# Attention scores from an unpadded query tile: row-half matmuls into two PSUM banks, with the bias, sinks and probability order rearranged to match

A Trainium2 kernel in raw Bass, reviewed for correctness before it was run.

## The reference

~~~python
import jax, jax.numpy as jnp
from jax import lax
import numpy as np
D_MODEL = 2048
BATCH = 1
SEQ = 256
DEPTH = 1
DEC_BATCH = 1
DEC_SEQ = 64
PAST_LEN = 128
CHUNK = 64
WINDOW = 128
WIN_CHUNKS = WINDOW // CHUNK
HEAD_DIM = 64
ATTN_WIDTH = D_MODEL // 2
N_Q_HEADS = ATTN_WIDTH // HEAD_DIM
N_KV_HEADS = N_Q_HEADS // 4
GQA_GROUP = N_Q_HEADS // N_KV_HEADS
KV_WIDTH = N_KV_HEADS * HEAD_DIM
POOL_WINDOWS = (2, 4, 8, 16)
N_POOL_GROUPS = len(POOL_WINDOWS)
POOL_WIDTH = D_MODEL - ATTN_WIDTH
POOL_GROUP_WIDTH = POOL_WIDTH // N_POOL_GROUPS
POOL_HIST = max(POOL_WINDOWS) - 1
D_FF = 4 * D_MODEL
PLE_DIM = 256
IN_WIDTH = ATTN_WIDTH + 2 * KV_WIDTH + POOL_WIDTH + 2 * D_MODEL
NORM_EPS = 1e-6
MASK_VALUE = -1e30
kernel_name = "chunk_causal_swa_sink_pool_hybrid_step"
def rmsnorm(x, g):
    xf = x.astype(jnp.float32)
    xf = xf * lax.rsqrt(jnp.mean(xf * xf, axis=-1, keepdims=True) + NORM_EPS)
    return (xf * g.astype(jnp.float32)).astype(x.dtype)
def alibi_slopes():
    h = np.arange(1, N_Q_HEADS + 1, dtype=np.float32)
    slopes = np.power(np.float32(2.0), -8.0 * h / N_Q_HEADS).astype(np.float32)
    return jnp.asarray(slopes).reshape(N_KV_HEADS, GQA_GROUP)
def block_attn(q, k, v, q_pos, k_pos, sinks):
    s = jnp.einsum('bnqkgd,bnskd->bnkgqs', q, k).astype(jnp.float32) * (HEAD_DIM ** -0.5)
    dist = jnp.abs(q_pos[:, :, None] - k_pos[:, None, :]).astype(jnp.float32)
    s = s - alibi_slopes()[None, None, :, :, None, None] * dist[None, :, None, None]
    qc = q_pos // CHUNK
    kc = k_pos // CHUNK
    valid = ((k_pos[:, None, :] >= 0)
             & (kc[:, None, :] <= qc[:, :, None])
             & (kc[:, None, :] > qc[:, :, None] - WIN_CHUNKS))
    s = jnp.where(valid[None, :, None, None], s, MASK_VALUE)
    sink = jnp.broadcast_to(sinks.astype(jnp.float32).reshape(N_KV_HEADS, GQA_GROUP)[None, None, :, :, None, None],
                            s.shape[:-1] + (1,))
    probs = jax.nn.softmax(jnp.concatenate([s, sink], axis=-1), axis=-1)[..., :-1]
    return jnp.einsum('bnkgqs,bnskd->bnqkgd', probs.astype(v.dtype), v)
def window_attention(q, k, v, hist_k, hist_v, sinks):
    bsz, L = q.shape[0], q.shape[1]
    if hist_k is None:
        nc = L // CHUNK
        qb = q.reshape(bsz, nc, CHUNK, N_KV_HEADS, GQA_GROUP, HEAD_DIM)
        kc = k.reshape(bsz, nc, CHUNK, N_KV_HEADS, HEAD_DIM)
        vc = v.reshape(bsz, nc, CHUNK, N_KV_HEADS, HEAD_DIM)
        pad = jnp.zeros_like(kc[:, :1])
        kb = jnp.concatenate([jnp.concatenate([pad, kc[:, :-1]], axis=1), kc], axis=2)
        vb = jnp.concatenate([jnp.concatenate([pad, vc[:, :-1]], axis=1), vc], axis=2)
        q_pos = jnp.arange(L, dtype=jnp.int32).reshape(nc, CHUNK)
        k_pos = jnp.concatenate([q_pos - CHUNK, q_pos], axis=1)
        new_k, new_v = k[:, -WINDOW:], v[:, -WINDOW:]
    else:
        qb = q.reshape(bsz, 1, L, N_KV_HEADS, GQA_GROUP, HEAD_DIM)
        k_all = jnp.concatenate([hist_k, k], axis=1)
        v_all = jnp.concatenate([hist_v, v], axis=1)
        kb, vb = k_all[:, None], v_all[:, None]
        q_pos = (PAST_LEN + jnp.arange(L, dtype=jnp.int32))[None]
        k_pos = jnp.concatenate([PAST_LEN - WINDOW + jnp.arange(WINDOW, dtype=jnp.int32),
                                 q_pos[0]])[None]
        new_k, new_v = k_all[:, -WINDOW:], v_all[:, -WINDOW:]
    out = block_attn(qb, kb, vb, q_pos, k_pos, sinks)
    return out.reshape(bsz, L, ATTN_WIDTH), new_k, new_v
def pool_mix(u, hist, pos0):
    L = u.shape[1]
    xp = jnp.concatenate([hist, u], axis=1).astype(jnp.float32)
    cs = jnp.concatenate([jnp.zeros_like(xp[:, :1]), jnp.cumsum(xp, axis=1)], axis=1)
    pos = pos0 + jnp.arange(L, dtype=jnp.int32)
    parts = []
    for g, w in enumerate(POOL_WINDOWS):
        sl = slice(g * POOL_GROUP_WIDTH, (g + 1) * POOL_GROUP_WIDTH)
        total = cs[:, POOL_HIST + 1:, sl] - cs[:, POOL_HIST + 1 - w:POOL_HIST + 1 - w + L, sl]
        cnt = jnp.minimum(w, pos + 1).astype(jnp.float32)
        parts.append(total / cnt[None, :, None])
    mean = jnp.concatenate(parts, axis=-1)
    return (mean - u.astype(jnp.float32)).astype(u.dtype)
def trunk_layer(h, p, hist_k, hist_v, hist_u, pos0, lw):
    bsz, L, _ = h.shape
    n1 = rmsnorm(h, lw['g_mix'])
    z = n1 @ lw['w_in']
    o = np.cumsum([0, ATTN_WIDTH, KV_WIDTH, KV_WIDTH, POOL_WIDTH, D_MODEL, D_MODEL])
    q = z[..., o[0]:o[1]].reshape(bsz, L, N_Q_HEADS, HEAD_DIM)
    k = z[..., o[1]:o[2]].reshape(bsz, L, N_KV_HEADS, HEAD_DIM)
    v = z[..., o[2]:o[3]].reshape(bsz, L, N_KV_HEADS, HEAD_DIM)
    u = z[..., o[3]:o[4]]
    g_a = z[..., o[4]:o[5]]
    g_b = z[..., o[5]:o[6]]
    a, new_k, new_v = window_attention(q, k, v, hist_k, hist_v, lw['sinks'])
    a = a @ lw['w_branch_a']
    if hist_u is None:
        hist_u = jnp.zeros((bsz, POOL_HIST, POOL_WIDTH), u.dtype)
        new_u = u[:, -POOL_HIST:]
    else:
        new_u = jnp.concatenate([hist_u, u], axis=1)[:, -POOL_HIST:]
    d = pool_mix(u, hist_u, pos0).reshape(bsz, L, N_POOL_GROUPS, POOL_GROUP_WIDTH)
    d = jnp.einsum('blgc,gce->blge', d, lw['pool_group_w']).reshape(bsz, L, POOL_WIDTH)
    b = (d * lw['pool_scale']) @ lw['w_branch_b']
    m = jax.nn.sigmoid(g_a) * a + jax.nn.sigmoid(g_b) * b
    h = h + m @ lw['w_out']
    hid = rmsnorm(h, lw['g_mlp']) @ lw['w_up']
    h = h + jnp.square(jax.nn.relu(hid)) @ lw['w_down']
    gate = jax.nn.sigmoid(rmsnorm(h, lw['g_ple']) @ lw['w_ple_gate'])
    e = rmsnorm((p @ lw['w_ple_proj']).astype(h.dtype), lw['g_ple_post'])
    h = h + gate * e
    return h, new_k, new_v, new_u
def setup_inputs(seed: int = 0) -> dict:
    key = jax.random.key(seed)
    ks = jax.random.split(key, 24)
    nrm = lambda k, shape, s=1.0: (jax.random.normal(k, shape, jnp.float32) * s)
    gain = lambda k, shape: 1.0 + 0.1 * jax.random.normal(k, shape, jnp.float32)
    return {
        'x_prompt': nrm(ks[0], (BATCH, SEQ, D_MODEL)),
        'x_sample': nrm(ks[1], (DEC_BATCH, DEC_SEQ, D_MODEL)),
        'cache_k': nrm(ks[2], (DEPTH, DEC_BATCH, WINDOW, N_KV_HEADS, HEAD_DIM)),
        'cache_v': nrm(ks[3], (DEPTH, DEC_BATCH, WINDOW, N_KV_HEADS, HEAD_DIM)),
        'state_pool': nrm(ks[4], (DEPTH, DEC_BATCH, POOL_HIST, POOL_WIDTH)),
        'p_prompt': nrm(ks[5], (DEPTH, BATCH, SEQ, PLE_DIM)),
        'p_sample': nrm(ks[6], (DEPTH, DEC_BATCH, DEC_SEQ, PLE_DIM)),
        'g_mix': gain(ks[7], (DEPTH, D_MODEL)),
        'w_in': nrm(ks[8], (DEPTH, D_MODEL, IN_WIDTH), D_MODEL ** -0.5),
        'attn_sinks': nrm(ks[9], (DEPTH, N_Q_HEADS), 0.5),
        'w_branch_a': nrm(ks[10], (DEPTH, ATTN_WIDTH, D_MODEL), ATTN_WIDTH ** -0.5),
        'pool_group_w': nrm(ks[11], (DEPTH, N_POOL_GROUPS, POOL_GROUP_WIDTH, POOL_GROUP_WIDTH), POOL_GROUP_WIDTH ** -0.5),
        'pool_scale': gain(ks[12], (DEPTH, POOL_WIDTH)),
        'w_branch_b': nrm(ks[13], (DEPTH, POOL_WIDTH, D_MODEL), POOL_WIDTH ** -0.5),
        'w_out': nrm(ks[14], (DEPTH, D_MODEL, D_MODEL), D_MODEL ** -0.5),
        'g_mlp': gain(ks[15], (DEPTH, D_MODEL)),
        'w_up': nrm(ks[16], (DEPTH, D_MODEL, D_FF), D_MODEL ** -0.5),
        'w_down': nrm(ks[17], (DEPTH, D_FF, D_MODEL), D_FF ** -0.5),
        'g_ple': gain(ks[18], (DEPTH, D_MODEL)),
        'w_ple_gate': nrm(ks[19], (DEPTH, D_MODEL, D_MODEL), D_MODEL ** -0.5),
        'w_ple_proj': nrm(ks[20], (DEPTH, PLE_DIM, D_MODEL), PLE_DIM ** -0.5),
        'g_ple_post': gain(ks[21], (DEPTH, D_MODEL)),
        'g_final': gain(ks[22], (D_MODEL,)),
    }
def reference(x_prompt, x_sample, cache_k, cache_v, state_pool, p_prompt, p_sample,
              g_mix, w_in, attn_sinks, w_branch_a, pool_group_w, pool_scale, w_branch_b,
              w_out, g_mlp, w_up, w_down, g_ple, w_ple_gate, w_ple_proj, g_ple_post, g_final):
    hp, hs = x_prompt, x_sample
    kp_l, vp_l, up_l, ksl, vsl, usl = [], [], [], [], [], []
    for i in range(DEPTH):
        lw = {'g_mix': g_mix[i], 'w_in': w_in[i], 'sinks': attn_sinks[i],
              'w_branch_a': w_branch_a[i], 'pool_group_w': pool_group_w[i],
              'pool_scale': pool_scale[i], 'w_branch_b': w_branch_b[i], 'w_out': w_out[i],
              'g_mlp': g_mlp[i], 'w_up': w_up[i], 'w_down': w_down[i], 'g_ple': g_ple[i],
              'w_ple_gate': w_ple_gate[i], 'w_ple_proj': w_ple_proj[i], 'g_ple_post': g_ple_post[i]}
        hp, kp, vp, up = trunk_layer(hp, p_prompt[i], None, None, None, 0, lw)
        hs, kk, vv, uu = trunk_layer(hs, p_sample[i], cache_k[i], cache_v[i], state_pool[i], PAST_LEN, lw)
        kp_l.append(kp); vp_l.append(vp); up_l.append(up)
        ksl.append(kk); vsl.append(vv); usl.append(uu)
    y_prompt = rmsnorm(hp, g_final)
    y_sample = rmsnorm(hs, g_final)
    new_k_prompt = jnp.stack(kp_l, 0)
    new_v_prompt = jnp.stack(vp_l, 0)
    new_pool_prompt = jnp.stack(up_l, 0)
    new_k_sample = jnp.stack(ksl, 0)
    new_v_sample = jnp.stack(vsl, 0)
    new_pool_sample = jnp.stack(usl, 0)
    return (y_prompt, y_sample, new_k_prompt, new_v_prompt, new_pool_prompt,
            new_k_sample, new_v_sample, new_pool_sample)
_drawn_inputs = setup_inputs
def setup_inputs(seed=0):
    import zlib
    import numpy as np
    out = dict(_drawn_inputs(seed))
    spreads = {}
    factors = {'attn_sinks': 8.0, 'g_ple': 4.642}
    for name, (base, spread) in spreads.items():
        noise = np.random.default_rng([zlib.crc32(name.encode()), seed]).standard_normal(out[name].shape)
        drawn = base * np.exp(spread * noise) if base else spread * noise
        out[name] = __import__('jax').numpy.asarray(drawn.astype(out[name].dtype))
    for name, factor in factors.items():
        out[name] = (out[name] * factor).astype(out[name].dtype)
    return out
~~~

## The kernel before

This version passed the check below.

Parts that the change does not touch are left out, as marked.

~~~python
from contextlib import ExitStack, contextmanager
import concourse.bass as bass
from concourse import mybir
ALU = mybir.AluOpType
ACT = mybir.ActivationFunctionType
AX = mybir.AxisListType
F32 = mybir.dt.float32
F32R = mybir.dt.float32r
P = 128
D = 2048
SEQ, DEC = 256, 64
T = DEC + SEQ
CHUNK = 64
HD = 64
NH, NKV = 16, 4
FF = 4 * D
PLE = 256
POOL_W = (16, 8, 4, 2)
HIST = max(POOL_W) - 1
EPS = 1e-6
MASK = -1e30
KD = D // P
KA = KD // 2
KP = PLE // P
NPAIR = NKV * HD // P
QPP = KA // NPAIR
FB = 4
KF = FF // P // FB
TILES = 16
UNIT = TILES * P
HALF = UNIT // 2
RAW = 4
SPLIT = 4
BANKS = 4
AHEAD = 2
SPLIT_AFTER = (6, 12)
U_KV = 0
U_Q = U_KV + 2 * NPAIR
U_U = U_Q + KA
U_POOL = U_U + KA
U_MIX = U_POOL + 1
MIX = 6
U_OUT = U_MIX + KA * MIX
U_P0 = U_OUT + KD
U_MLP = U_P0 + 1
U_P1 = U_MLP + (FB - 1) * 2 * KF
U_LAST = U_P1 + 1
U_GATE = U_LAST + 2 * KF
UNITS = U_GATE + KD
C_U = U_U
C_POOL = U_POOL
C_MIX = C_POOL + KA
C_OUT = C_MIX + KA * 8
C_P0 = C_OUT + KD
C_MLP = C_P0 + KD // 2
C_P1 = C_MLP + (FB - 1) * 2 * KF
C_LAST = C_P1 + KD // 2
C_GATE = C_LAST + 2 * KF
assert RAW == 4 and not any(c % BANKS for c in (C_U, C_POOL, C_MIX, C_OUT, C_P0, C_MLP, C_P1, C_LAST, C_GATE))
KX = 3 * CHUNK + SEQ
NB = T // CHUNK
KEYS = 2 * CHUNK
def window(b):
    return 0 if b == 0 else CHUNK * (b + 1)
PL = 2 * HIST + T
PL_S, PL_P = HIST, 2 * HIST + DEC
GROUPS = [(b, p) for p in range(NPAIR) for b in range(NB)]
NG = len(GROUPS)
STEPS = NG + 3
U_STEP = U_Q + QPP
assert U_STEP + STEPS - 1 == U_POOL
DOUBLINGS = [POOL_W[c * P * len(POOL_W) // (KA * P)].bit_length() - 1 for c in range(KA)]
DOUBLED = [sum(DOUBLINGS[:c + 1]) for c in range(KA)]
# ... lines 74 to 77 left out
LAST_BLOCKS = (0, P, T - P)
LAST_NEW = (0, P, 2 * P)
NL = len(LAST_BLOCKS)
Y_PARTS = ((0, 2), (2, 6), (6, 11), (11, KD))
# ... lines 82 to 86 left out
def encoder_step(nc, x, cache_k, cache_v, hist, p_in, weights, gains, post_scale, sinks, alibi,
                 inv_count, ident_in, y, kv_prompt, kv_sample, pool_out):
    ctx = ExitStack()
    with ctx:
        def sb(name, cols, dt=F32, on=ctx):
            return on.enter_context(nc.sbuf_tensor(name, [P, cols], dt))
        def psum(name):
            return ctx.enter_context(nc.psum_tensor(name, [P, 512], F32))
        def sem(name):
            return ctx.enter_context(nc.semaphore(name))
# ... lines 97 to 103 left out
        with ExitStack() as early:
            d_hi, d_lo = sb("d_hi", KA * T, F32R, early), sb("d_lo", KA * T, F32R, early)
            vt = sb("vt", NB * NPAIR * P, F32, early)
            bias = sb("bias", KA * KEYS, F32, early)
            prob = sb("prob", 3 * QPP * KEYS, F32, early)
            prob_t = sb("prob_t", 2 * QPP * P, F32, early)
            odd_sum = prob_t[:, 0:T]
            mx, neg, rs, es, rec = (sb(n, NG * QPP, F32, early) for n in ("mx", "neg", "rs", "es", "rec"))
        xb_hi, xb_lo = sb("xb_hi", KD * T, F32R), sb("xb_lo", KD * T, F32R)
        with ExitStack() as early:
            a_hi, a_lo = sb("a_hi", KA * T, F32R, early), sb("a_lo", KA * T, F32R, early)
            with ExitStack() as earlier:
                q = sb("q", 2 * KA * T, F32, earlier)
            b_hi, b_lo = sb("b_hi", KA * T, F32R, early), sb("b_lo", KA * T, F32R, early)
        e = sb("e", KD * T)
        p_raw = sb("p_raw", KP * T)
        p_hi, p_lo = sb("p_hi", KP * T, F32R), sb("p_lo", KP * T, F32R)
        e_sq = sb("e_sq", T)
        diag = sb("diag", NL * P)
        last_var, last_r = sb("last_var", NL), sb("last_r", NL)
        sb("unused", 4 * KA * T - KD * T - 3 * KP * T - T - NL * (P + 2))
        with ExitStack() as early:
            pline = sb("pline", 2 * PL, F32, early)
            pacc = sb("pacc", 2 * PL, F32, early)
            pfix = sb("pfix", HIST, F32, early)
            icnt = sb("icnt", len(POOL_W) * HIST, F32, early)
            hst = sb("hst", KA * HIST, F32, early)
            tail = sb("tail", KA * 2 * HIST, F32, early)
        sg = sb("sg", 4 * T)
        ple = sb("ple", T)
        re = sb("re", T)
        tv = sb("tv", 2 * T)
        sq = sb("sq", 2 * T)
        sumsq, esum = sb("sumsq", T), sb("esum", T)
        r = sb("r", T)
        ones, ident = sb("ones", P), sb("ident", P)
        g_all = sb("g_all", 5 * KD)
        G_MIX, G_MLP, G_PLE, G_POST, G_FIN = range(5)
        pscale = sb("pscale", KA)
        sink = sb("sink", KA)
        def gain(g, c):
            return g_all[:, bass.ds(g * KD + c, 1)]
        def tt(c):
            return bass.ds(c * T, T)
        def duo(t, parity):
            return t[:, parity * T:(parity + 1) * T]
        def x_square(c):
            return duo(tv if c & 2 else sq, c % 2)
        acc = [psum(f"acc{i}") for i in range(BANKS)]
        s_ps, t_ps, o_ps, m_ps = psum("s_ps"), psum("t_ps"), psum("o_ps"), psum("m_ps")
        sums = (m_ps, s_ps)
        raw_in = [sem(f"raw_in{i}") for i in range(RAW)]
        hi_done = sem("hi_done")
        lo_done = sem("lo_done")
        used = sem("used")
        full = sem("full")
        taken = sem("taken")
        first_in = [sem(f"first_in{u}") for u in range(AHEAD)]
        x_in = [sem(f"x_in{i}") for i in range(4)]
        gains_in, const_in = sem("gains_in"), sem("const_in")
        kv_cache = sem("kv_cache")
        h_in = sem("h_in")
        p_loaded = sem("p_loaded")
        out_small = sem("out_small")
        y_out = sem("y_out")
        fill = sem("fill")
        xh, xl = sem("xh"), sem("xl")
        xs = sem("xs")
        xadd, xodd = sem("xadd"), sem("xodd")
        n_mm = sem("n_mm")
        n_var = sem("n_var")
        n_first = sem("n_first")
        n_std = sem("n_std")
        n_r = sem("n_r")
        v_tr, v_copy = sem("v_tr"), sem("v_copy")
        q_zero = sem("q_zero")
        line_a = sem("line_a")
        line_s = sem("line_s")
        dbl = sem("dbl")
        p_d = sem("p_d")
        ph, pl = sem("ph"), sem("pl")
        bh = sem("bh")
        at_qk = sem("at_qk")
        at_s = sem("at_s")
        at_c = sem("at_c")
        at_m = sem("at_m")
        at_e = sem("at_e")
        at_r = sem("at_r")
# ... lines 192 to 198 left out
        fh, fl = sem("fh"), sem("fl")
        fs, fa = sem("fs"), sem("fa")
        hc = sem("hc")
        zero = sem("zero")
        eh, el = sem("eh"), sem("el")
        e_s, e_add = sem("e_s"), sem("e_add")
        uh, ul = sem("uh"), sem("ul")
        gs = sem("gs")
        gv = sem("gv")
        diag_done = sem("diag_done")
        spread = sem("spread")
        yv = sem("yv")
        CONSTS = 16 * 6
        block = ctx.enter_context(nc.Block())
        @block.sync
        def _(sp):
            def load(u, slot):
                nc.sync.dma_start(raw[:, slot * UNIT:(slot + 1) * UNIT],
                                  weights[bass.ds(u * P, P), :]).then_inc(raw_in[slot], 16)
            def load_half(u, half, done):
                cols = half * HALF
                nc.sync.dma_start(raw[:, u * UNIT + cols:u * UNIT + cols + HALF],
                                  weights[u * P:(u + 1) * P, cols:cols + HALF]).then_inc(done, 16)
            def load_x(i):
                part = slice(i * 4 * T, (i + 1) * 4 * T)
                nc.sync.dma_start(h[:, part], x[:, part]).then_inc(x_in[i], 16)
            nc.sync.dma_start(g_all[:, :], gains).then_inc(gains_in, 16)
            load_half(0, 0, first_in[0])
            load_x(0)
            load_x(1)
            load_half(0, 1, raw_in[0])
            load_x(2)
            load_x(3)
            load_half(1, 0, first_in[1])
            load_half(1, 1, raw_in[1])
            load(2, 2)
            for dst, src in ((pscale, post_scale), (sink, sinks), (icnt, inv_count), (ident, ident_in),
                             (hst, hist), (bias, alibi)):
                nc.sync.dma_start(dst[:, :], src).then_inc(const_in, 16)
            load(3, 3)
            with fours(sp, RAW, UNITS - UNITS % RAW) as u:
                for s in range(RAW):
                    sp.wait_ge(lo_done, 2 * u + (2 * s - 2 * RAW + 2))
                    load(u + s, s)
            for u in range(UNITS - UNITS % RAW, UNITS):
                sp.wait_ge(lo_done, 2 * (u - RAW) + 2)
                load(u, u % RAW)
        @block.gpsimd
        def _(pool):
            nc.gpsimd.memset(odd_sum, 0.0).then_inc(xodd, 1)
            for n in range(KD // 2):
                pool.wait_ge(xs, 2 * n + 2)
                pool.wait_ge(xodd, n + 1)
                nc.gpsimd.tensor_tensor(odd_sum, odd_sum, x_square(2 * n + 1), ALU.add).then_inc(xodd, 1)
            nc.gpsimd.memset(q[:, :], 0.0).then_inc(q_zero, 1)
            def probabilities(g):
                pool.wait_ge(at_r, g + 1)
                pg = prob[:, (g % 3) * QPP * KEYS:(g % 3 + 1) * QPP * KEYS].rearrange("p (c k) -> p c k", c=QPP)
                of = rec[:, g * QPP:(g + 1) * QPP].unsqueeze(2).broadcast_to([P, QPP, KEYS])
                nc.gpsimd.tensor_tensor(pg, pg, of, ALU.mult).then_inc(at_p, 1)
            for g in range(U_U - U_STEP - 1):
                probabilities(g)
            n = 0
            for c in range(KA):
                src = pline[:, (c % 2) * PL:(c % 2 + 1) * PL]
                pool.wait_ge(line_a, c + 1)
                pool.wait_ge(taken, C_U + c + 1)
                for k in range(DOUBLINGS[c]):
                    s = 1 << k
                    if k == 0 and c >= 2:
                        pool.wait_ge(p_d, 2 * c - 2)
                    if k == 1 and c:
                        pool.wait_ge(p_d, 2 * c)
                    dst = pacc[:, (n % 2) * PL:(n % 2 + 1) * PL]
                    if n:
                        pool.wait_ge(dbl, n)
                    nc.gpsimd.tensor_tensor(dst[:, 2 * s - 1:PL], src[:, 2 * s - 1:PL], src[:, s - 1:PL - s],
                                            ALU.add).then_inc(dbl, 1)
                    n += 1
                    src = dst
                if U_U - U_STEP - 1 + c < NG:
                    probabilities(U_U - U_STEP - 1 + c)
            for c in range(KD):
                pool.wait_ge(taken, (C_P0 if c < KD // 2 else C_P1 - KD // 2) + c + 1)
                if c:
                    pool.wait_ge(e_add, c)
                nc.gpsimd.tensor_tensor(e_sq[:, :], e[:, tt(c)], e[:, tt(c)], ALU.mult).then_inc(e_s, 1)
                pool.wait_ge(e_s, c + 1)
                nc.gpsimd.tensor_tensor(esum[:, :], esum[:, :], e_sq[:, :], ALU.add).then_inc(e_add, 1)
        @block.tensor
        def _(pe):
            def unit(u, parity, chunk, bank, depth, x_hi, x_lo, moving=None, ready=None, inner=False):
                for t in range(TILES):
                    o, k = divmod(t, depth)
                    half = t // 8
                    if t % 8 == 0:
                        pe.wait_ge(lo_done, 2 * u + (half + 1))
                    if k == 0 and not (isinstance(chunk, int) and chunk + o < BANKS):
                        pe.wait_ge(taken, chunk + (o - BANKS + 1))
                    if ready:
                        ready(o, k)
# ... lines 300 to 306 left out
                    if t % 8 == 7:
                        mm.then_inc(used, 1)
                    elif inner and k == depth - 1:
                        mm.then_inc(full, 1)
            def partition_sum(n, *sources):
                if n >= 2:
                    pe.wait_ge(n_var, n - 1)
                for i, src in enumerate(sources):
                    mm = nc.tensor.matmul(sums[n % 2][:, 0:T], ones[:, :], src,
                                          start=i == 0, stop=i == len(sources) - 1)
                mm.then_inc(n_mm, 1)
            def step(i):
                if 0 <= i - 3 < NG:
                    g = i - 3
                    b, p = GROUPS[g]
                    pe.wait_ge(at_tc, g + 1)
                    if g:
                        pe.wait_ge(at_l, g)
                    src = prob_t[:, (g % 2) * QPP * P:(g % 2 + 1) * QPP * P].rearrange(
                        "k (c s t) -> k c s t", c=QPP, s=2)
                    for side in range(2):
                        at = (b * NPAIR + p) * P + side * HD
                        out = o_ps[side * HD:(side + 1) * HD, 0:QPP * CHUNK].rearrange("d (c t) -> d c t", c=QPP)
                        mm = nc.tensor.matmul(out, vt[:, at:at + HD], src[:, :, side, :], start=True, stop=True)
                    mm.then_inc(at_o, 1)
                if 0 <= i - 2 < NG:
                    g = i - 2
                    pe.wait_ge(at_p, g + 1)
                    if g:
                        pe.wait_ge(at_tc, g)
                    for c in range(QPP):
                        at = ((g % 3) * QPP + c) * KEYS
                        mm = nc.tensor.transpose(t_ps[:, c * P:(c + 1) * P], prob[:, at:at + KEYS], ident[:, :])
                    mm.then_inc(at_t, 1)
                if i < NG:
                    b, p = GROUPS[i]
                    if i:
                        pe.wait_ge(at_s, i)
                    else:
                        pe.wait_ge(v_copy, 3)
                    if b == 0:
                        pe.wait_ge(taken, U_Q + (p + 1) * QPP)
                    kc = p * KX + window(b)
                    for c in range(QPP):
                        qc = ((p * QPP + c) * NB + b) * P
                        mm = nc.tensor.matmul(s_ps[:, c * KEYS:(c + 1) * KEYS], q[:, qc:qc + P],
                                              kx[:, kc:kc + KEYS], start=True, stop=True)
                    mm.then_inc(at_qk, 1)
            for u in range(U_KV, U_STEP):
                unit(u, u % 2, u, u % BANKS, KD, xa_hi, xa_lo,
                     ready=(lambda o, k: pe.wait_ge(xl, k + 1)) if u == 0 else None)
                if u == 2:
                    pe.wait_ge(xadd, KD // 2)
                    pe.wait_ge(xodd, KD // 2 + 1)
                    partition_sum(0, sumsq[:, :], odd_sum)
            pe.wait_ge(taken, U_Q)
            pe.wait_ge(kv_cache, 32)
            pe.wait_ge(const_in, CONSTS)
            for n in range(NB * NPAIR):
                b, p = divmod(n, NPAIR)
# ... lines 367 to 369 left out
                if n % 4 == 3 or n == NB * NPAIR - 1:
                    mm.then_inc(v_tr, 1)
            for u in range(U_STEP, U_POOL):
                unit(u, u % 2, u, u % BANKS, KD, xa_hi, xa_lo)
                step(u - U_STEP)
            unit(U_POOL, U_POOL % 2, C_POOL, 0, 2, d_hi, d_lo, moving=lambda o, k: o // 2 * 2 + k,
                 ready=lambda o, k: pe.wait_ge(pl, o // 2 * 2 + k + 1), inner=True)
            step(STEPS - 1)
            with pe.Fori(0, KA // 2, 1) as j:
# ... lines 379 to 389 left out
            def embed(u, chunk):
                unit(u, u % 2, chunk, 0, KP, p_hi, p_lo, moving=lambda o, k: k,
                     ready=lambda o, k: pe.wait_ge(el, k + 1), inner=True)
            embed(U_P0, C_P0)
            pe.wait_ge(fa, 2 + KD)
# ... lines 395 to 424 left out
            for i, at in enumerate(LAST_BLOCKS):
                mm = nc.tensor.matmul(m_ps[:, i:i + 1], sumsq[:, at:at + P], ones[:, 0:1], start=True, stop=True)
            mm.then_inc(n_mm, 1)
            pe.wait_ge(fs, 3 * KD)
            for i, at in enumerate(LAST_BLOCKS):
                last = (KD - 1) % 2 * T + at
                mm = nc.tensor.matmul(t_ps[:, i:i + 1], sq[:, last:last + P], ones[:, 0:1], start=True, stop=True)
            mm.then_inc(n_mm, 1)
            for i, at in enumerate(LAST_BLOCKS):
                pe.wait_ge(diag_done, i + 1)
                new = LAST_NEW[i]
                mm = nc.tensor.matmul(s_ps[:, new:at + P], ones[:, :], diag[:, i * P + new - at:(i + 1) * P],
                                      start=True, stop=True)
            mm.then_inc(spread, 1)
        @block.scalar
        def _(act):
            def split(u, at, halves=range(2)):
                slot = at % RAW
                for half in halves:
# ... lines 444 to 448 left out
                    if not (isinstance(u, int) and u < AHEAD):
                        act.wait_ge(used, 2 * u + (half - SPLIT + 1))
                    dst = (2 * (at % 2) + half) * HALF
                    src = slot * UNIT + half * HALF
# ... lines 453 to 472 left out
            for c in range(KD):
                if c >= 4:
                    act.wait_ge(*((xodd, c // 2) if c % 2 else (xadd, c // 2 - 1)))
                nc.scalar.activation(x_square(c), h[:, tt(c)], ACT.Square).then_inc(xs, 1)
                if c in SPLIT_AFTER:
# ... lines 478 to 484 left out
            for u in range(2, U_STEP):
                ahead(u, u)
            act.wait_ge(taken, U_Q)
            act.wait_ge(kv_cache, 32)
            for n, line in enumerate((kx, vx)):
                lv = line.rearrange("p (n k) -> p n k", n=NPAIR)
                for dst, cols in ((kv_sample, lv[:, :, 0:KEYS]), (kv_prompt, lv[:, :, KX - KEYS:KX])):
                    nc.scalar.dma_start(dst[n].rearrange("(n p) k -> p n k", p=P), cols).then_inc(out_small, 16)
            for n, bank in enumerate((s_ps, t_ps, o_ps)):
                act.wait_ge(v_tr, n + 1)
                m = min(4, NB * NPAIR - 4 * n) * P
                nc.scalar.activation(vt[:, 4 * n * P:4 * n * P + m], bank[:, 0:m], ACT.Copy).then_inc(v_copy, 1)
            def step(i):
                if 0 <= i - 3 < NG:
# ... lines 499 to 559 left out
            with act.Fori(0, KA // 2, 1) as jj:
                for g in range(2):
                    at = U_MIX + g * MIX
                    u, j = jj * (2 * MIX) + at, jj * 2 + g
                    for s in range(4):
                        ahead(u + s, at + s)
                        act.wait_ge(taken, j * 8 + (C_MIX + s + 1))
                        nc.scalar.activation(sg[:, tt(s)], sg[:, tt(s)], ACT.Sigmoid).then_inc(ms, 1)
                    ahead(u + 4, at + 4)
# ... lines 569 to 578 left out
            def out_chunks(first, end):
                with fours(act, first, end) as i:
                    for s in range(4):
                        ahead(i + (U_OUT + s), U_OUT + s)
                        act.wait_ge(taken, i + (C_OUT + s + 1))
                        finish(i + s, i + s, G_MLP, xa_hi, s % 2)
            out_chunks(0, KD - 4)
# ... lines 586 to 591 left out
            def up(u0, c0, n, at):
                with fours(act, 0, KF) as i:
                    for s in range(4):
                        ahead(i + u0 + s, at + s)
                        act.wait_ge(taken, i + c0 + (s + 1))
                        act.wait_ge(ul, i + n + (s + 1))
                        nc.scalar.activation(duo(sq, s % 2), duo(tv, s % 2), ACT.Square)
# ... lines 599 to 608 left out
            def last_down(first, end):
                with fours(act, first, end) as i:
                    for s in range(4):
                        ahead(i + (U_LAST + KF + s), U_LAST + KF + s)
                        act.wait_ge(taken, i + (C_LAST + KF + s + 1))
                        finish(i + (KD + s), i + s, G_PLE, xa_hi, s % 2)
            last_down(0, 4)
# ... lines 616 to 619 left out
            def gate(n, parity):
                act.wait_ge(taken, n + (C_GATE + 1))
                nc.scalar.activation(duo(tv, parity), duo(tv, parity), ACT.Sigmoid).then_inc(gs, 1)
                if isinstance(n, int) and n == KD - 1:
# ... lines 624 to 645 left out
        def _(dve):
            def split(u, at, halves=range(2)):
                for half in halves:
                    dve.wait_ge(hi_done, 2 * u + (half + 1))
                    dst = (2 * (at % 2) + half) * HALF
                    src = (at % RAW) * UNIT + half * HALF
                    nc.vector.tensor_tensor(w_lo[:, dst:dst + HALF], raw[:, src:src + HALF],
                                            w_hi[:, dst:dst + HALF], ALU.subtract).then_inc(lo_done, 1)
            def ahead(u, at, halves=range(2)):
                split(u + AHEAD, at + AHEAD, halves)
# ... lines 656 to 670 left out
            def newton(n, var, out, cols=T):
                v, f = var[:, 0:cols], out[:, 0:cols]
                dve.wait_ge(n_r, 4 * n + 1)
                nc.vector.tensor_tensor(v, v, f, ALU.mult).then_inc(n_r, 1)
                dve.wait_ge(n_r, 4 * n + 2)
                nc.vector.scalar_tensor_tensor(out=v, in0=v, scalar=-0.5, in1=f,
                                               op0=ALU.mult, op1=ALU.mult).then_inc(n_r, 1)
                dve.wait_ge(n_r, 4 * n + 3)
                nc.vector.scalar_tensor_tensor(out=f, in0=v, scalar=1.5, in1=f,
                                               op0=ALU.add, op1=ALU.mult).then_inc(n_r, 1)
                dve.wait_ge(n_r, 4 * n + 4)
            def clear_sum(n):
# ... lines 683 to 695 left out
            for c in range(KD):
                dve.wait_ge(xh, c + 1)
                nc.vector.scalar_tensor_tensor(out=xa_lo[:, tt(c)], in0=h[:, tt(c)], scalar=gain(G_MIX, c),
                                               in1=xa_hi[:, tt(c)], op0=ALU.mult, op1=ALU.subtract).then_inc(xl, 1)
                if c == 7:
                    split(0, 0, [1])
            split(1, 1)
            for c in range(0, KD, 2):
                dve.wait_ge(xs, c + 1)
                if c:
                    dve.wait_ge(xadd, c // 2)
                nc.vector.tensor_tensor(sumsq[:, :], sumsq[:, :], x_square(c), ALU.add).then_inc(xadd, 1)
                if c in SPLIT_AFTER:
                    ahead(SPLIT_AFTER.index(c), SPLIT_AFTER.index(c))
# ... lines 710 to 714 left out
            for n, line in enumerate((kx, vx)):
                for p in range(NPAIR):
                    u = n * NPAIR + p
                    dve.wait_ge(used, 2 * u + 2)
                    at = p * KX
                    nc.vector.tensor_tensor(line[:, at + CHUNK:at + 2 * CHUNK], acc[u][:, 0:DEC], r[:, 0:DEC], ALU.mult)
                    nc.vector.tensor_tensor(line[:, at + 3 * CHUNK:at + KX], acc[u][:, DEC:T], r[:, DEC:T],
                                            ALU.mult).then_inc(taken, 1)
                    if u == 0:
                        ahead(2, 2, [1])
                    if u == 3:
                        ahead(3, 3)
            clear_sum(0)
            def queries(u):
                dve.wait_ge(used, 2 * u + 2)
                at = (u - U_Q) * 2 * T
                for side in range(2):
                    rows = slice(side * HD, (side + 1) * HD)
                    ins = nc.vector.tensor_tensor(
                        q[rows, at:at + 2 * T].rearrange("p (b s t) -> p b s t", b=NB, s=2)[:, :, side, :],
                        acc[u % BANKS][rows, 0:T].rearrange("p (b t) -> p b t", b=NB),
                        r[rows, :].rearrange("p (b t) -> p b t", b=NB), ALU.mult)
                ins.then_inc(taken, 1)
                ahead(u, u)
            dve.wait_ge(q_zero, 1)
            for u in range(U_Q, U_STEP):
                queries(u)
            small = [0]
            def link(ins):
                small[0] += 1
                ins.then_inc(at_c, 1)
                dve.wait_ge(at_c, small[0])
            def step(i):
                if 0 <= i - 3 < NG:
                    g = i - 3
                    b, p = GROUPS[g]
                    dve.wait_ge(at_h, g + 1)
# ... lines 752 to 759 left out
                    dve.wait_ge(at_e, g + 1)
                    link(nc.vector.tensor_tensor(rs[:, mine], rs[:, mine], es[:, mine], ALU.add))
                    nc.vector.reciprocal(rec[:, mine], rs[:, mine]).then_inc(at_r, 1)
                if i < NG:
                    b, p = GROUPS[i]
                    mine = slice(i * QPP, (i + 1) * QPP)
                    pg = prob[:, (i % 3) * QPP * KEYS:(i % 3 + 1) * QPP * KEYS]
                    pg3 = pg.rearrange("p (c k) -> p c k", c=QPP)
                    dve.wait_ge(at_qk, i + 1)
                    if i >= 3:
                        dve.wait_ge(at_t, i - 2)
                    nc.vector.scalar_tensor_tensor(
                        out=pg, in0=s_ps[:, :], scalar=HD ** -0.5,
                        in1=bias[:, p * QPP * KEYS:(p + 1) * QPP * KEYS], op0=ALU.mult, op1=ALU.add).then_inc(at_s, 1)
                    dve.wait_ge(at_s, i + 1)
                    if b == 1:
                        link(nc.vector.memset(pg3[:, :, 0:CHUNK], MASK))
                    link(nc.vector.tensor_reduce(mx[:, mine], pg3, AX.X, ALU.max))
                    link(nc.vector.tensor_tensor(mx[:, mine], mx[:, mine], sink[:, p * QPP:(p + 1) * QPP], ALU.max))
                    link(nc.vector.tensor_scalar(neg[:, mine], mx[:, mine], -1.0, None, ALU.mult))
                    nc.vector.tensor_tensor(es[:, mine], sink[:, p * QPP:(p + 1) * QPP], neg[:, mine],
                                            ALU.add).then_inc(at_m, 1)
            def pool_mean(c):
                w = POOL_W[c // 2]
                line = pline[:, (c % 2) * PL:(c % 2 + 1) * PL]
                k = (DOUBLED[c] - 1) % 2
# ... lines 786 to 790 left out
                        out=out[:, a - HIST:z - HIST] if a == PL_S else out[:, DEC + HIST:T], in0=sums[:, a:z],
                        scalar=1.0 / w, in1=line[:, a:z], op0=ALU.mult, op1=ALU.subtract)
                g = c // 2
                nc.vector.tensor_tensor(pfix[:, :], sums[:, PL_P:PL_P + HIST], icnt[:, g * HIST:(g + 1) * HIST],
                                        ALU.mult).then_inc(p_d, 1)
                dve.wait_ge(p_d, 2 * c + 1)
                nc.vector.tensor_tensor(out[:, DEC:DEC + HIST], pfix[:, :], line[:, PL_P:PL_P + HIST],
                                        ALU.subtract).then_inc(p_d, 1)
            def pool_low(c):
                dve.wait_ge(ph, c + 1)
                nc.vector.tensor_tensor(d_lo[:, tt(c)], duo(tv, c % 2), d_hi[:, tt(c)], ALU.subtract).then_inc(pl, 1)
            dve.wait_ge(const_in, CONSTS)
            for u in range(U_STEP, U_U):
                queries(u)
                step(u - U_STEP)
            for u in range(U_U, U_POOL):
                c = u - U_U
                dve.wait_ge(used, 2 * u + 2)
                if c >= 2:
                    dve.wait_ge(line_s, c - 1)
                line = pline[:, (c % 2) * PL:(c % 2 + 1) * PL]
                ps = acc[u % BANKS]
                nc.vector.tensor_tensor(line[:, PL_S:PL_S + DEC], ps[:, 0:DEC], r[:, 0:DEC], ALU.mult)
                nc.vector.tensor_tensor(line[:, PL_P:PL], ps[:, DEC:T], r[:, DEC:T], ALU.mult).then_inc(taken, 1)
                if c:
                    pool_mean(c - 1)
# ... lines 817 to 821 left out
            for c in range(KA):
# ... lines 823 to 830 left out
                nc.vector.scalar_tensor_tensor(out=b_lo[:, tt(c)], in0=acc[c % BANKS][:, 0:T],
                                               scalar=pscale[:, c:c + 1], in1=b_hi[:, tt(c)], op0=ALU.mult, op1=ALU.subtract).then_inc(taken, 1)
            ahead(U_POOL, U_POOL)
            step(STEPS - 1)
            with dve.Fori(0, KA // 2, 1) as jj:
                for g in range(2):
# ... lines 837 to 840 left out
                    for s in range(4):
                        dve.wait_ge(used, 2 * u + (2 * s + 2))
                        nc.vector.tensor_tensor(sg[:, tt(s)], acc[s][:, 0:T], r[:, :], ALU.mult).then_inc(taken, 1)
                        ahead(u + s, at + s)
                    for s in range(2):
                        dve.wait_ge(used, 2 * u + (2 * 4 + s + 1))
                        dve.wait_ge(ms, j * 4 + (s + 1))
                        nc.vector.tensor_tensor(sg[:, tt(s)], acc[s][:, 0:T], sg[:, tt(s)], ALU.mult).then_inc(taken, 1)
                    ahead(u + 4, at + 4)
                    for s in range(2):
                        dve.wait_ge(used, 2 * u + (2 * 5 + s + 1))
                        dve.wait_ge(ms, j * 4 + (2 + s + 1))
                        nc.vector.tensor_tensor(sg[:, tt(2 + s)], acc[2 + s][:, 0:T], sg[:, tt(2 + s)],
                                                ALU.mult).then_inc(taken, 1)
                        dve.wait_ge(taken, c0 + (6 + s + 1))
                        m = bass.ds((j * 2 + s) * T, T)
                        nc.vector.tensor_tensor(xb_hi[:, m], sg[:, tt(s)], sg[:, tt(2 + s)], ALU.add)
                        nc.vector.tensor_tensor(sg[:, tt(s)], sg[:, tt(s)], sg[:, tt(2 + s)], ALU.add).then_inc(mv, 1)
                        dve.wait_ge(mv, j * 2 + (s + 1))
                        nc.vector.tensor_tensor(xb_lo[:, m], sg[:, tt(s)], xb_hi[:, m], ALU.subtract).then_inc(ml, 1)
                    ahead(u + 5, at + 5)
            def residual(c, bank, out):
                nc.vector.tensor_tensor(out, h[:, tt(c)], acc[bank][:, 0:T], ALU.add).then_inc(taken, 1)
            def finish(n, c, g, high, low, parity):
                dve.wait_ge(fh, n + 1)
                nc.vector.scalar_tensor_tensor(out=low[:, tt(c)], in0=duo(tv, parity), scalar=gain(g, c),
                                               in1=high[:, tt(c)], op0=ALU.mult, op1=ALU.subtract).then_inc(fl, 1)
                add_square(n, parity)
            def add_square(n, parity):
                dve.wait_ge(fs, n + 1)
                dve.wait_ge(fa, n + 2)
                nc.vector.tensor_tensor(sumsq[:, :], sumsq[:, :], duo(sq, parity), ALU.add).then_inc(fa, 1)
            dve.wait_ge(h_in, 16)
            def out_chunks(first, end):
# ... lines 875 to 887 left out
            def embed(u, n):
                for o in range(KD // 2):
                    small_ready(dve, used, full, u, 1 + n, o)
                    nc.vector.tensor_copy(e[:, tt(n * (KD // 2) + o)], acc[o % BANKS][:, 0:T]).then_inc(taken, 1)
                    if o % 4 == 3:
                        ahead(u, u, [o // 4])
# ... lines 894 to 896 left out
            def up(u0, c0, n, at):
                with fours(dve, 0, KF) as i:
                    for s in range(4):
                        dve.wait_ge(used, 2 * i + 2 * u0 + (2 * s + 2))
                        nc.vector.scalar_tensor_tensor(out=duo(tv, s % 2), in0=acc[s][:, 0:T], scalar=0.0,
                                                       in1=r[:, :], op0=ALU.max, op1=ALU.mult).then_inc(taken, 1)
                        ahead(i + u0 + s, at + s)
                        dve.wait_ge(uh, i + n + (s + 1))
# ... lines 905 to 932 left out
            def ple_chunk(n, bank, between=None):
                parity = bank % 2
                dve.wait_ge(hc, n + (2 * KD + 1))
                dve.wait_ge(used, 2 * n + (2 * U_GATE + 2))
                nc.vector.tensor_tensor(duo(tv, parity), acc[bank][:, 0:T], r[:, :], ALU.mult).then_inc(taken, 1)
                if between:
                    between()
                nc.vector.scalar_tensor_tensor(out=ple[:, :], in0=e[:, tt(n)], scalar=gain(G_POST, n), in1=re[:, :],
                                               op0=ALU.mult, op1=ALU.mult).then_inc(gv, 1)
                dve.wait_ge(gv, 3 * n + 1)
                dve.wait_ge(gs, n + 1)
                nc.vector.tensor_tensor(ple[:, :], ple[:, :], duo(tv, parity), ALU.mult).then_inc(gv, 1)
                dve.wait_ge(gv, 3 * n + 2)
                nc.vector.tensor_tensor(duo(tv, parity), h[:, tt(n)], ple[:, :], ALU.add).then_inc(gv, 1)
                if not (isinstance(n, int) and n == KD - 1):
                    add_square(n + 2 * KD, parity)
# ... lines 949 to 956 left out
            for i in range(NL):
                nc.vector.tensor_scalar(diag[:, i * P:(i + 1) * P], ident[:, :], last_r[:, i:i + 1], None,
                                        ALU.mult).then_inc(diag_done, 1)
            dve.wait_ge(hc, 2 + 3 * KD)
            dve.wait_ge(spread, 1)
            for a, z in Y_PARTS:
                part = h[:, a * T:z * T].rearrange("p (c t) -> p c t", c=z - a)
                nc.vector.tensor_tensor(part, part, s_ps[:, 0:T].unsqueeze(1).broadcast_to([P, z - a, T]),
                                        ALU.mult).then_inc(yv, 1)
def _tiles(w, np):
    i, o = w.shape
# ... lines 968 to 973 left out
def kernel(**inputs):
# ... lines 975 to 1033 left out
    for name, v in arrays.items():
        v = np.ascontiguousarray(v)
        sent[f"in_{name}"] = v
        args[name] = nc.dram_tensor(f"in_{name}", v.shape, mybir.dt.from_np(v.dtype), kind="ExternalInput").ap()
    for name, shape in outs.items():
        args[name] = nc.dram_tensor(f"out_{name}", shape, F32, kind="ExternalOutput").ap()
# ... lines 1040 to 1051 left out
~~~

## The change

The change removes the zero-padded, block-diagonal query tile. Each head side now contracts only its own 64 rows of `q` and `kx`, and two query chunks sit side by side as the 128 output rows. The two sides write separate banks of one two-bank PSUM tensor, which a single Vector instruction scales and biases. The ALiBi bias is loaded by sliced DMAs and the sinks by DMAs plus four GpSimd copies, so both follow the new (odd, t) rows and (side, c) columns. The probability-times-value matmuls read the transposed probabilities in the new order.

~~~diff
--- before.py
+++ after.py
@@ -112,9 +112,9 @@
         xb_hi, xb_lo = sb("xb_hi", KD * T, F32R), sb("xb_lo", KD * T, F32R)
         with ExitStack() as early:
             a_hi, a_lo = sb("a_hi", KA * T, F32R, early), sb("a_lo", KA * T, F32R, early)
             with ExitStack() as earlier:
-                q = sb("q", 2 * KA * T, F32, earlier)
+                q = sb("q", KA * T, F32, earlier)
             b_hi, b_lo = sb("b_hi", KA * T, F32R, early), sb("b_lo", KA * T, F32R, early)
         e = sb("e", KD * T)
         p_raw = sb("p_raw", KP * T)
         p_hi, p_lo = sb("p_hi", KP * T, F32R), sb("p_lo", KP * T, F32R)
@@ -139,9 +139,9 @@
         ones, ident = sb("ones", P), sb("ident", P)
         g_all = sb("g_all", 5 * KD)
         G_MIX, G_MLP, G_PLE, G_POST, G_FIN = range(5)
         pscale = sb("pscale", KA)
-        sink = sb("sink", KA)
+        sink, sink_in = sb("sink", KA), sb("sink_in", 2 * KA)
         def gain(g, c):
             return g_all[:, bass.ds(g * KD + c, 1)]
         def tt(c):
             return bass.ds(c * T, T)
@@ -149,9 +149,12 @@
             return t[:, parity * T:(parity + 1) * T]
         def x_square(c):
             return duo(tv if c & 2 else sq, c % 2)
         acc = [psum(f"acc{i}") for i in range(BANKS)]
-        s_ps, t_ps, o_ps, m_ps = psum("s_ps"), psum("t_ps"), psum("o_ps"), psum("m_ps")
+        sm_ps = ctx.enter_context(nc.psum_tensor("sm_ps", [P, 2 * 512], F32))
+        s_ps, m_ps = sm_ps[:, 0:512], sm_ps[:, 512:1024]
+        scores = (s_ps, m_ps)
+        t_ps, o_ps = psum("t_ps"), psum("o_ps")
         sums = (m_ps, s_ps)
         raw_in = [sem(f"raw_in{i}") for i in range(RAW)]
         hi_done = sem("hi_done")
         lo_done = sem("lo_done")
@@ -175,9 +178,9 @@
         n_first = sem("n_first")
         n_std = sem("n_std")
         n_r = sem("n_r")
         v_tr, v_copy = sem("v_tr"), sem("v_copy")
-        q_zero = sem("q_zero")
+        sink_done = sem("sink_done")
         line_a = sem("line_a")
         line_s = sem("line_s")
         dbl = sem("dbl")
         p_d = sem("p_d")
@@ -207,9 +210,9 @@
         gv = sem("gv")
         diag_done = sem("diag_done")
         spread = sem("spread")
         yv = sem("yv")
-        CONSTS = 16 * 6
+        CONSTS = 16 * (8 + 4 * NPAIR)
         block = ctx.enter_context(nc.Block())
         @block.sync
         def _(sp):
             def load(u, slot):
@@ -231,12 +234,24 @@
             load_x(3)
             load_half(1, 0, first_in[1])
             load_half(1, 1, raw_in[1])
             load(2, 2)
-            for dst, src in ((pscale, post_scale), (sink, sinks), (icnt, inv_count), (ident, ident_in),
-                             (hst, hist), (bias, alibi)):
+            for dst, src in ((pscale, post_scale), (icnt, inv_count), (ident, ident_in), (hst, hist)):
                 nc.sync.dma_start(dst[:, :], src).then_inc(const_in, 16)
             load(3, 3)
+            for n in range(4 * NPAIR):
+                p, side, odd = n // 4, n // 2 % 2, n % 2
+                to, of = (slice(h * CHUNK, (h + 1) * CHUNK) for h in (odd, side))
+                at, half = p * QPP, QPP // 2
+                nc.sync.dma_start(
+                    bias[to, (at + side * half) * KEYS:(at + (side + 1) * half) * KEYS].rearrange(
+                        "t (c k) -> t c k", c=half),
+                    alibi[of, at * KEYS:(at + QPP) * KEYS].rearrange(
+                        "t (c o k) -> t c o k", c=half, o=2)[:, :, odd, :]).then_inc(const_in, 16)
+            for n in range(4):
+                side, odd = divmod(n, 2)
+                to, of = (slice(h * CHUNK, (h + 1) * CHUNK) for h in (odd, side))
+                nc.sync.dma_start(sink_in[to, side * KA:(side + 1) * KA], sinks[of, :]).then_inc(const_in, 16)
             with fours(sp, RAW, UNITS - UNITS % RAW) as u:
                 for s in range(RAW):
                     sp.wait_ge(lo_done, 2 * u + (2 * s - 2 * RAW + 2))
                     load(u + s, s)
@@ -249,14 +264,25 @@
             for n in range(KD // 2):
                 pool.wait_ge(xs, 2 * n + 2)
                 pool.wait_ge(xodd, n + 1)
                 nc.gpsimd.tensor_tensor(odd_sum, odd_sum, x_square(2 * n + 1), ALU.add).then_inc(xodd, 1)
-            nc.gpsimd.memset(q[:, :], 0.0).then_inc(q_zero, 1)
+            pool.wait_ge(xodd, KD // 2 + 1)
+            pool.wait_ge(const_in, CONSTS)
+            for n in range(4):
+                if n:
+                    pool.wait_ge(sink_done, n)
+                side, odd = divmod(n, 2)
+                rows = slice(odd * CHUNK, (odd + 1) * CHUNK)
+                nc.gpsimd.tensor_copy(
+                    sink[rows, :].rearrange("t (p s c) -> t p s c", p=NPAIR, s=2)[:, :, side, :],
+                    sink_in[rows, side * KA:(side + 1) * KA].rearrange("t (p c o) -> t p c o", p=NPAIR, o=2)[:, :, :, odd]
+                ).then_inc(sink_done, 1)
             def probabilities(g):
                 pool.wait_ge(at_r, g + 1)
                 pg = prob[:, (g % 3) * QPP * KEYS:(g % 3 + 1) * QPP * KEYS].rearrange("p (c k) -> p c k", c=QPP)
                 of = rec[:, g * QPP:(g + 1) * QPP].unsqueeze(2).broadcast_to([P, QPP, KEYS])
                 nc.gpsimd.tensor_tensor(pg, pg, of, ALU.mult).then_inc(at_p, 1)
+            pool.wait_ge(sink_done, 4)
             for g in range(U_U - U_STEP - 1):
                 probabilities(g)
             n = 0
             for c in range(KA):
@@ -322,13 +348,13 @@
                     pe.wait_ge(at_tc, g + 1)
                     if g:
                         pe.wait_ge(at_l, g)
                     src = prob_t[:, (g % 2) * QPP * P:(g % 2 + 1) * QPP * P].rearrange(
-                        "k (c s t) -> k c s t", c=QPP, s=2)
+                        "k (s c t) -> k s c t", s=2, c=QPP)
                     for side in range(2):
                         at = (b * NPAIR + p) * P + side * HD
                         out = o_ps[side * HD:(side + 1) * HD, 0:QPP * CHUNK].rearrange("d (c t) -> d c t", c=QPP)
-                        mm = nc.tensor.matmul(out, vt[:, at:at + HD], src[:, :, side, :], start=True, stop=True)
+                        mm = nc.tensor.matmul(out, vt[:, at:at + HD], src[:, side, :, :], start=True, stop=True)
                     mm.then_inc(at_o, 1)
                 if 0 <= i - 2 < NG:
                     g = i - 2
                     pe.wait_ge(at_p, g + 1)
@@ -346,12 +372,14 @@
                         pe.wait_ge(v_copy, 3)
                     if b == 0:
                         pe.wait_ge(taken, U_Q + (p + 1) * QPP)
                     kc = p * KX + window(b)
-                    for c in range(QPP):
-                        qc = ((p * QPP + c) * NB + b) * P
-                        mm = nc.tensor.matmul(s_ps[:, c * KEYS:(c + 1) * KEYS], q[:, qc:qc + P],
-                                              kx[:, kc:kc + KEYS], start=True, stop=True)
+                    for c in range(QPP // 2):
+                        qc = ((p * QPP // 2 + c) * NB + b) * P
+                        for side in range(2):
+                            rows = slice(side * HD, (side + 1) * HD)
+                            mm = nc.tensor.matmul(scores[side][:, c * KEYS:(c + 1) * KEYS], q[rows, qc:qc + P],
+                                                  kx[rows, kc:kc + KEYS], start=True, stop=True)
                     mm.then_inc(at_qk, 1)
             for u in range(U_KV, U_STEP):
                 unit(u, u % 2, u, u % BANKS, KD, xa_hi, xa_lo,
                      ready=(lambda o, k: pe.wait_ge(xl, k + 1)) if u == 0 else None)
@@ -726,18 +754,14 @@
                         ahead(3, 3)
             clear_sum(0)
             def queries(u):
                 dve.wait_ge(used, 2 * u + 2)
-                at = (u - U_Q) * 2 * T
-                for side in range(2):
-                    rows = slice(side * HD, (side + 1) * HD)
-                    ins = nc.vector.tensor_tensor(
-                        q[rows, at:at + 2 * T].rearrange("p (b s t) -> p b s t", b=NB, s=2)[:, :, side, :],
-                        acc[u % BANKS][rows, 0:T].rearrange("p (b t) -> p b t", b=NB),
-                        r[rows, :].rearrange("p (b t) -> p b t", b=NB), ALU.mult)
-                ins.then_inc(taken, 1)
+                two, odd = divmod(u - U_Q, 2)
+                nc.vector.tensor_tensor(
+                    q[:, two * 2 * T:(two + 1) * 2 * T].rearrange("p (b o t) -> p b o t", b=NB, o=2)[:, :, odd, :],
+                    acc[u % BANKS][:, 0:T].rearrange("p (b t) -> p b t", b=NB),
+                    r[:, :].rearrange("p (b t) -> p b t", b=NB), ALU.mult).then_inc(taken, 1)
                 ahead(u, u)
-            dve.wait_ge(q_zero, 1)
             for u in range(U_Q, U_STEP):
                 queries(u)
             small = [0]
             def link(ins):
@@ -768,10 +792,13 @@
                     dve.wait_ge(at_qk, i + 1)
                     if i >= 3:
                         dve.wait_ge(at_t, i - 2)
                     nc.vector.scalar_tensor_tensor(
-                        out=pg, in0=s_ps[:, :], scalar=HD ** -0.5,
-                        in1=bias[:, p * QPP * KEYS:(p + 1) * QPP * KEYS], op0=ALU.mult, op1=ALU.add).then_inc(at_s, 1)
+                        out=pg.rearrange("p (s k) -> p s k", s=2),
+                        in0=sm_ps[:, :].rearrange("p (s k) -> p s k", s=2)[:, :, 0:QPP // 2 * KEYS],
+                        scalar=HD ** -0.5,
+                        in1=bias[:, p * QPP * KEYS:(p + 1) * QPP * KEYS].rearrange("p (s k) -> p s k", s=2),
+                        op0=ALU.mult, op1=ALU.add).then_inc(at_s, 1)
                     dve.wait_ge(at_s, i + 1)
                     if b == 1:
                         link(nc.vector.memset(pg3[:, :, 0:CHUNK], MASK))
                     link(nc.vector.tensor_reduce(mx[:, mine], pg3, AX.X, ALU.max))
@@ -799,8 +826,9 @@
             def pool_low(c):
                 dve.wait_ge(ph, c + 1)
                 nc.vector.tensor_tensor(d_lo[:, tt(c)], duo(tv, c % 2), d_hi[:, tt(c)], ALU.subtract).then_inc(pl, 1)
             dve.wait_ge(const_in, CONSTS)
+            dve.wait_ge(sink_done, 4)
             for u in range(U_STEP, U_U):
                 queries(u)
                 step(u - U_STEP)
             for u in range(U_U, U_POOL):
~~~

## The check

The check is the build for the chip, then a run in the instruction-level simulator with its race detector on. The run must end, and the outputs must be finite and agree with the reference within bounds. The ways it can end:

A. it passes
B. a data race: two accesses to the same memory (SBUF, PSUM or DRAM) that nothing orders, a PSUM bank conflict among them
C. a semaphore race: a wait that different increments can meet, or an increment or clear that is not ordered with a wait and can change what the wait sees
D. deadlock or hang: instructions wait on each other for ever, whether the build finds the cycle, the simulator stops, or the run times out
E. NaN or inf turns up in an output or on the way
F. wrong values: finite, but they differ from the reference by more than the check allows
G. a read of memory that was never written or still holds another tile's data, or an access out of bounds
H. the build refuses the kernel: no space, an operand or instruction that the hardware rules do not allow, or a check of the builder such as low-precision accumulation
I. the chip stops the program with an error

## The review, before the run

**Query layout.** `queries` writes column `two*640 + b*128 + odd*64 + t`. The matmul reads `qc = ((p * QPP // 2 + c) * NB + b) * P`, which is `(2p+c)*640 + b*128`. These agree, and four blocks of 640 fill `KA * T = 2560`. Eight units write every `(two, odd)`, so losing the memset leaves no unwritten column. Pair p's scores wait for `taken >= U_Q + (p + 1) * QPP`, which covers its four units.

**Reuse of q's bytes.** `b_hi` now covers all of `q`, including the half read last by pair 1. `b_hi` holds results derived from unit `U_POOL`, which PE issues after steps 0 to 11. The last score step is 9. Allocation after `earlier` closes is unchanged, because `b_hi, b_lo` already set the extent.

**Score banks (least trusted).** `s_ps` and `m_ps` are column slices of `sm_ps`, one bank each, and the PSUM total is still eight banks. Rows 0–63 write `s_ps` and rows 64–127 write `m_ps`, so concurrent row tiles never share a bank. The Trainium skill's PSUM page makes sharing one an error.
- Each bank gets 2 × 128 columns on all 128 partitions. The DVE reads exactly `0:QPP // 2 * KEYS` = 256 of each.
- `start=True` for c=1 clears bits, not c=0's finished data. The old code did this four times in one bank.
- One `at_qk` increment sits on the last matmul. The skill's TensorE page says matmuls complete in program order, and the column-tiled `o_ps` pair already relies on this.
- Rewriting waits on `at_s >= i`, which the instruction reading both banks increments.
- `m_ps` earlier held norm 0's sum. That value feeds `r`, then `kx` and `q`, then `taken`, which PE waits on at i=0. `s_ps` is released by `v_copy >= 3`. Later `partition_sum` uses come after attention.

**Bias.** The eight DMAs put `alibi[side rows, p, c, odd]` at `bias[odd rows, p, side, c]`. Both shapes are [64, 2, 128], and the destinations are disjoint. The scaling instruction views out, in0 and in1 as [P, 2, 256]. It has one PSUM input.

**Sinks.** `sink[odd rows, p*4 + side*2 + c]` receives `sinks[side rows, p*4 + 2c + odd]`, matching the score columns. The max and the `es` add both slice `p * QPP`, which is correct.

**Probabilities.** Transposed columns are (side, c, odd, t). Viewed as `k (s c t)` with c=4, index `2c+odd` is the original chunk, so `o_ps` keeps its old order. The softmax statistics keep four columns per group, and the `b == 1` mask acts on keys only.

**Counts.** `const_in` receives 4 + 8 + 4 = 16 DMAs, or 256, and `CONSTS = 16 * (8 + 4 * NPAIR)` = 256. Every shown wait uses the full value. `sink_done` goes 1 to 4, with each copy waiting for the previous one; DVE and Pool wait for 4. `xodd` reaches 1 + 8 = `KD // 2 + 1`.

**Lost ordering from `q_zero`.** It also ordered Pool's last read of `tv`/`sq` before DVE's later writes. Pool now waits on `xodd` before the copies and DVE waits on `sink_done`. PE's `xodd` wait before the sum gives a second path.

**Deadlock.** Pool's copies need the ACT squares and unblocked DMAs only. Nothing waits back on DVE's step loop.

**Build.** Operands start at partition 0 or 64, and lhsT and rhs share the start. `s_ps` and `m_ps` become access patterns, but every shown use slices them, which such objects support. `sink_in` adds 64 bytes per partition; some allocations are not shown, so this is a small risk. The two-bank read uses a step of 512 elements; the skill's advanced-details page allows one instruction to read several banks.

**Numerics.** Dropping products with zeros leaves the same sums.

A 0.86, B 0.04, C 0.01, D 0.01, E 0.01, F 0.03, G 0.01, H 0.03, I 0.00

Forecast: A

## The result

The version passed the check. It also gave the right result on a Trainium2 chip.

## An earlier try

An earlier version of this change failed with a data race:

~~~text
RaceCondition: Serialization hazard (Pool instruction with Q7 core 4 reading SBUF partitions 64-79 then Pool instruction with Q7 core 0 reading SBUF partitions 64-79): the earlier instruction is Pool instruction #14 and engine Pool is only synchronized with Pool instructions through #13 when the current instruction issues; two Q7 cores both reading, or both writing, the same 16 SBUF partitions at the same time can corrupt data and hang the Pool engine (seen on trn2 hardware). Make the Pool engine wait for the earlier instruction's completion before it issues the current one.
Earlier instruction:
I-168 :  PL TensorTensor wait:S[xodd]>=8 out=[dt.float32@prob_t_set:[[1024, 128], [1, 320]]] in=[dt.float32@prob_t_set:[[1024, 128], [1, 320]], dt.float32@tv_set+320:[[640, 128], [1, 320]]] op=AluOpType.add  update:S[xodd]++1
Current instruction:
I-171 :  PL TensorCopy out=[dt.float32@sink_set+512:[[8, 64], [4, 2], [1, 2]]] in=[dt.float32@sink_in_set+1025:[[16, 64], [2, 4]]]  update:S[sink_done]++1
~~~

From that version to this one:

~~~diff
--- before.py
+++ after.py
@@ -259,31 +259,35 @@
                 sp.wait_ge(lo_done, 2 * (u - RAW) + 2)
                 load(u, u % RAW)
         @block.gpsimd
         def _(pool):
             nc.gpsimd.memset(odd_sum, 0.0).then_inc(xodd, 1)
             for n in range(KD // 2):
                 pool.wait_ge(xs, 2 * n + 2)
                 pool.wait_ge(xodd, n + 1)
                 nc.gpsimd.tensor_tensor(odd_sum, odd_sum, x_square(2 * n + 1), ALU.add).then_inc(xodd, 1)
+            pool.wait_ge(xodd, KD // 2 + 1)
             pool.wait_ge(const_in, CONSTS)
             for n in range(4):
+                if n:
+                    pool.wait_ge(sink_done, n)
                 side, odd = divmod(n, 2)
                 rows = slice(odd * CHUNK, (odd + 1) * CHUNK)
                 nc.gpsimd.tensor_copy(
                     sink[rows, :].rearrange("t (p s c) -> t p s c", p=NPAIR, s=2)[:, :, side, :],
                     sink_in[rows, side * KA:(side + 1) * KA].rearrange("t (p c o) -> t p c o", p=NPAIR, o=2)[:, :, :, odd]
                 ).then_inc(sink_done, 1)
             def probabilities(g):
                 pool.wait_ge(at_r, g + 1)
                 pg = prob[:, (g % 3) * QPP * KEYS:(g % 3 + 1) * QPP * KEYS].rearrange("p (c k) -> p c k", c=QPP)
                 of = rec[:, g * QPP:(g + 1) * QPP].unsqueeze(2).broadcast_to([P, QPP, KEYS])
                 nc.gpsimd.tensor_tensor(pg, pg, of, ALU.mult).then_inc(at_p, 1)
+            pool.wait_ge(sink_done, 4)
             for g in range(U_U - U_STEP - 1):
                 probabilities(g)
             n = 0
             for c in range(KA):
                 src = pline[:, (c % 2) * PL:(c % 2 + 1) * PL]
                 pool.wait_ge(line_a, c + 1)
                 pool.wait_ge(taken, C_U + c + 1)
                 for k in range(DOUBLINGS[c]):
                     s = 1 << k
~~~

## Which parts matter

Each of these was run through the same check:

- the change without its part at lines 330 to 353 (from `mm = nc.tensor.matmul(out, vt[:, at:at + HD], src[:, :, side, :], star`) of the kernel before: was refused by the build ("AssertionError: matmul output free dimension mismatch: expected 128 (rhs free dimension), but got 256 /   line 1066, in kernel: encoder_step(nc, **args) /   line 314, in encoder_step: @block.tensor")

## Why

The version passed the check and gave the right result on the chip. The runs shown decide two places; the rest is read from the code.

**Pool copies at half height.** The four sink copies cover 64 partitions each, and two of them start at partition 64. The earlier try lacked `pool.wait_ge(xodd, KD // 2 + 1)` and failed with a data race between two Pool instructions.

The earlier instruction waits `S[xodd]>=8` and reads `tv_set+320`. That is trip n=7 of the odd-square loop, its last. The current one writes `sink_set+512`, which is 64 rows of 8, and reads `sink_in_set+1025`, which is 64 × 16 + 1. That is the copy with side 0 and odd 1, so n=1.

The message has core 4 reading partitions 64-79 in the first and core 0 reading the same partitions in the second. A copy that starts at partition 64 thus hands those rows to other cores than the 128-row add did. The waits in the loop let the last add start after seven adds, but nothing on Pool waited for the last add itself.

The wait for 9 does: one memset plus eight adds. The memset of `q` that stood there before covered all 128 partitions.

The fix also added `pool.wait_ge(sink_done, n)` and `pool.wait_ge(sink_done, 4)`. The runs do not separate these two from the `xodd` wait, so which of the three were needed is not run. By reading, the last has a second path: DVE passes `dve.wait_ge(sink_done, 4)` before its steps, and `probabilities` waits on `at_r`, which DVE raises in those steps.

**Order of the probabilities.** The transposed columns are now (side, c, odd, t). The run without lines 330 to 353 kept the new rearrange with the old `src[:, :, side, :]`. That slice holds 2 × 64 = 128 columns against 256 in `out`, and the build refused it. Lines 350 to 353, the score loop, were left out in the same run. The build stopped at the shape error, so that run says nothing about the score loop.

Keeping both old lines would fit in shape. The blocks `2c+side` taken for one side would then come from both sides, giving finite wrong values (not run).

**Score banks.** `scores[side]` sends rows 0–63 to `s_ps` and rows 64–127 to `m_ps`. Each bank takes 256 columns, and the Vector instruction reads `0:QPP // 2 * KEYS` of each half. PE writes the next step's scores only after `pe.wait_ge(at_s, i)`, which the instruction reading both banks raises. Sending both sides into one bank would let two row tiles write it at once (not run).

**Constants.** `const_in` gets 4 + 8 + 4 = 16 DMAs, which is 256 and equals `CONSTS`. A smaller constant would let a consumer start before the last bias or sink DMA lands (not run).

**Queries.** `two*640 + b*128 + odd*64` on the writing side meets `((p * QPP // 2 + c) * NB + b) * P` on the reading side. The eight units fill all 2560 columns, so no zero fill is needed.

The evidence does not settle which of the remaining waits are strictly necessary, nor what the omitted lines add to the ordering.

## On a chip

The pass was followed by a right result on a Trainium2 chip, but one result does not show that a hazard depending on timing is absent in other runs. The Pool hazard is of that kind by the tool message, which says overlapping cores can corrupt data and hang the engine. For the two score banks the claim rests on the code, since each row half writes its own bank.

## The review in hindsight

The forecast of A was right. The steps that carried it were the matching of query, bias, sink and probability indices, the count of 256 on `const_in`, and the finding that each row half keeps to its own bank.

There is one real gap. Under "Lost ordering from `q_zero`" the review explained the new `xodd` wait as protection of `tv` and `sq` against later DVE writes, with PE's wait as a second path. The earlier try shows another pair that this wait orders: Pool's last 128-partition add before a Pool copy starting at partition 64.

The review counted `sink_done` and noted that each copy waits for the previous one. It never asked which Q7 cores serve partitions 64 to 79 in the two instructions. The slices `rows = slice(odd * CHUNK, (odd + 1) * CHUNK)` against the full-height add, side by side in the Pool block, could have raised that question. Its "second path" through PE concerns `tv` and `sq` against DVE, and does not order the copy after the add.

## What to carry to other kernels

When a change puts a GpSimd instruction on part of the partitions next to full-height ones, check which core serves each group of 16 partitions in both. Program order on Pool does not order the cores, so wait on the earlier instruction's own completion, with the count of the last trip included. When an index order moves through a transpose, change the view and the slice together: the build refused one half without the other, while keeping both old lines would fit in shape.
